# A change to a kernel

A Trainium2 kernel in raw Bass. Each change is traced through the code before it is run; then its result is given, and at the end why.

## The inputs

From the reference program:

~~~python
D_MODEL = 1024
BATCH = 1
SEQ = 1024
DEPTH = 1
N_MIXERS = 4
EPS = 1e-6
SB_HEADS = 16
SB_HEAD_DIM = D_MODEL // SB_HEADS
SB_WIDTH = SB_HEADS * SB_HEAD_DIM
SB_BLOCK = 128
HG_HEAD_DIM = 128
HG_WIDTH = D_MODEL
HG_HEADS = HG_WIDTH // HG_HEAD_DIM
HG_CHUNK = 64
M2_WIDTH = 2 * D_MODEL
M2_HEAD_DIM = 64
M2_HEADS = M2_WIDTH // M2_HEAD_DIM
M2_GROUPS = 8
M2_STATE = 128
M2_CONV = 4
M2_CHUNK = 128
M2_CONV_DIM = M2_WIDTH + 2 * M2_GROUPS * M2_STATE
M2_IN = M2_WIDTH + M2_CONV_DIM + M2_HEADS
RET_HEADS = 4
RET_QK_DIM = D_MODEL // RET_HEADS
RET_V_WIDTH = 2 * D_MODEL
RET_V_DIM = RET_V_WIDTH // RET_HEADS
RET_CHUNK = 128
RET_ROT_BASE = 10000.0
RET_IN = 2 * D_MODEL + 2 * RET_V_WIDTH
kernel_name = "hybrid_interleaved_sb_hgrn2_ssd_retention"
F32 = jnp.float32
_drawn_inputs = setup_inputs
def setup_inputs(seed: int = 0) -> dict:
    key = jax.random.key(seed)
    ks = jax.random.split(key, 24)
    nA, nB, nC, nD = (_layers_of(m) for m in range(N_MIXERS))
    def w(k, shape, fan_in):
        return jax.random.normal(k, shape, F32) * (fan_in ** -0.5)
    def gain(k, shape):
        return 1.0 + 0.02 * jax.random.normal(k, shape, F32)
    dt0 = jnp.exp(jax.random.uniform(ks[12], (nC, M2_HEADS), F32, math.log(1e-3), math.log(1e-1)))
    return {
        "x": jax.random.normal(ks[0], (BATCH, SEQ, D_MODEL), F32),
        "norm_g": gain(ks[1], (DEPTH, D_MODEL)),
        "sb_w_in": w(ks[2], (nA, D_MODEL, 4 * SB_WIDTH), D_MODEL),
        "sb_w_out": w(ks[3], (nA, SB_WIDTH, D_MODEL), SB_WIDTH),
        "hg_w_in": w(ks[4], (nB, D_MODEL, 4 * HG_WIDTH), D_MODEL),
        "hg_lb_logits": 0.5 * jax.random.normal(ks[5], (DEPTH, HG_WIDTH), F32),
        "hg_norm_g": gain(ks[6], (nB, HG_WIDTH)),
        "hg_w_out": w(ks[7], (nB, HG_WIDTH, D_MODEL), HG_WIDTH),
        "m2_w_in": w(ks[8], (nC, D_MODEL, M2_IN), D_MODEL),
        "m2_conv_w": w(ks[9], (nC, M2_CONV, M2_CONV_DIM), M2_CONV),
        "m2_conv_b": 0.02 * jax.random.normal(ks[10], (nC, M2_CONV_DIM), F32),
        "m2_dt_bias": dt0 + jnp.log(-jnp.expm1(-dt0)),
        "m2_a_log": jnp.log(jax.random.uniform(ks[13], (nC, M2_HEADS), F32, 1.0, 16.0)),
        "m2_d": gain(ks[14], (nC, M2_HEADS)),
        "m2_norm_g": gain(ks[15], (nC, M2_WIDTH)),
        "m2_w_out": w(ks[16], (nC, M2_WIDTH, D_MODEL), M2_WIDTH),
        "ret_w_in": w(ks[17], (nD, D_MODEL, RET_IN), D_MODEL),
        "ret_w_out": w(ks[18], (nD, RET_V_WIDTH, D_MODEL), RET_V_WIDTH),
        "final_g": gain(ks[19], (D_MODEL,)),
    }
def setup_inputs(seed=0):
    import zlib
    import numpy as np
    out = dict(_drawn_inputs(seed))
    spreads = {}
    factors = {'norm_g': 4.656, 'final_g': 2.838}
    for name, (base, spread) in spreads.items():
        noise = np.random.default_rng([zlib.crc32(name.encode()), seed]).standard_normal(out[name].shape)
        drawn = base * np.exp(spread * noise) if base else spread * noise
        out[name] = __import__('jax').numpy.asarray(drawn.astype(out[name].dtype))
    for name, factor in factors.items():
        out[name] = (out[name] * factor).astype(out[name].dtype)
    return out
~~~

## The kernel

This version passes the check below. Parts that the changes do not touch are left out, as marked.

~~~python
from contextlib import ExitStack
import concourse.bass as bass
from concourse import mybir
ALU = mybir.AluOpType
ACT = mybir.ActivationFunctionType
F32 = mybir.dt.float32
F32R = mybir.dt.float32r
U8 = mybir.dt.uint8
P = 128
D = 1024
S = 1024
HEADS = 16
HD = D // HEADS
PAIRS = HEADS // 2
KB = D // P
HALF = 512
GQ = HALF // P
SLOTS = 16
EPS = 1e-6
SCALE = HD ** -0.5
UNITS0 = 3
# ... lines 22 to 28 left out
        hh, grp = ((1, 1), (0, 0), (0, 1), (1, 0))[s // 4]
        blocks = (2 * (s % 4), 2 * (s % 4) + 1) if grp else (s % 4,)
# ... lines 31 to 36 left out
STEADY, LAST = plan(True), plan(False)
FIRST_SKIPS = 8
def t_base(p):
    if isinstance(p, int) and p == PAIRS:
        return t_base(PAIRS - 1) + T_PER_PAIR - 2
    return T_PER_PAIR * p + (2 - FIRST_SKIPS)
def av_base(p):
    return AV_PER_PAIR * p - FIRST_SKIPS
def is_last(p):
    return isinstance(p, int) and p == PAIRS - 1
def is_tail(p):
    return isinstance(p, int) and p == PAIRS
def is_first(p):
    return isinstance(p, int) and p == 0
def wait(eng, sem, value):
    if not isinstance(value, int) or value > 0:
        eng.wait_ge(sem, value)
# ... lines 54 to 71 left out
def evac_at(p, s):
# ... lines 73 to 77 left out
    if is_last(p):
        return ("g", s // 4 - 1, 2 * UNITS0 + 8 * p + s // 4 - 1) if s in (4, 8) else None
    return kind_of(p, s - 1), ((s - 1) % 4) // 2, number
def gate_at(p, s):
    evac = evac_at(p, s)
    if not evac or evac[0] != "g":
# ... lines 84 to 92 stand in the diff
EARLY = [(n, b) for n in [*range(PARTIAL_TILES), *ORDER[:BANKS]] for b in range(PAIRS - 1)]
EARLY_BY_SLOT = {(PAIRS - 1, s): n for s, n in zip(range(8, 16), (2, 2, 2, 1, 4, 3, 3, 3))}
EARLY_BY_SLOT |= {(PAIRS, s): 4 for s in range(5)}
X_COUNT = [sum(ORDER[m] >= PARTIAL_TILES for m in range(at % 4, at + 1, 4)) for at in range(2 * KB)]
PARTIAL_SLOTS = (11, 13)
WO_RING = 4
WO_BY_SLOT = {5: (0,), 6: (1,), 7: (2,), 8: (3,), 9: (4, 5), 10: (6,), 12: (7,)}
# ... lines 100 to 106 stand in the diff
        def sb(name, shape, dt=F32):
            return ctx.enter_context(nc.sbuf_tensor(name, shape, dt))
        def ps(name, shape, dt=F32):
            return ctx.enter_context(nc.psum_tensor(name, shape, dt))
# ... lines 111 to 119 stand in the diff
        stage = sb("stage", [P, 2, HALF])
        gate = sb("gate", [P, S])
        oT = sb("oT", [P, S])
        o_split = sb("o_split", [P, 2, HALF], F32R)
        ident = sb("ident", [P, P])
        restart = sb("restart", [P, S], U8)
        g_col = sb("g_col", [P, KB])
        ssq = sb("ssq", [P, 2 * KB])
        rstd = sb("rstd", [P, KB])
        mean_sq = sb("mean_sq", [P, KB])
        newton = sb("newton", [P, KB])
        eps_col = sb("eps_col", [P, 1])
# ... lines 132 to 155 stand in the diff
        x_squared = sem("x_squared")
# ... lines 157 to 165 stand in the diff
        w_hi = sem("w_hi")
        w_ready = sem("w_ready")
        proj_done = sem("proj_done")
        stage_ready = sem("stage_ready")
        qk_hi = sem("qk_hi")
        qk_split = sem("qk_split")
        gate_sig = sem("gate_sig")
        gate_ready = sem("gate_ready")
# ... lines 174 to 179 left out
        t_done = sem("t_done")
# ... lines 181 to 199 left out
        ssq_summed = sem("ssq_summed")
# ... lines 201 to 203 left out
        fg_loaded = sem("fg_loaded")
        out_ready = sem("out_ready")
# ... lines 206 to 212 stand in the diff
            eng.wait_ge(av_done, AV_PER_PAIR * (PAIRS - 1 + n // KB))
        def wo_lo_part(engine, n):
# ... lines 215 to 221 stand in the diff
            return [stage[:, 0, :], stage[:, 1, :]] if b % 2 else [oT[:, 0:HALF], oT[:, HALF:S]]
        def split_of(p, half):
            if is_tail(p):
# ... lines 225 to 232 stand in the diff
            with eng.Fori(0, (PAIRS - 2) // 2) as two:
                for odd in range(2):
# ... lines 235 to 241 left out
        def _(sp):
            wo_v = w_out.rearrange("(b p) n -> b p n", p=P)
            def load_w(n, half, buf, columns):
                wait(sp, w_ready, n - 1)
                sp.dma_start(w_raw[:, buf, :], w_in[bass.ds(columns, 1), half, :, :]
                             .rearrange("a p n -> (a p) n")).then_inc(w_loaded[buf], 16)
            def swap_k(p, par):
                sp.wait_ge(qk_split, 4 * p + 2)
                wait(sp, z_ready, SLOTS * p - SLOTS)
                for hh in range(2):
                    for to in range(2):
# ... lines 253 to 265 stand in the diff
            swap_k(0, 0)
            def slot(p, par, s):
                if s % 4 < 2 and not (isinstance(p, int) and p >= PAIRS - 1):
                    m = s // 4
                    columns = p + (2 * KB + 1, 1, 3 * KB, KB + 2)[m]
                    load_w(2 * (UNITS0 + 1 + m) + 8 * p + s % 4, s % 4, s % 4, columns)
# ... lines 272 to 321 left out
            for n in range(PARTIAL_TILES):
                sp.wait_ge(gate_ready, 2 * PAIRS - 1 + n)
                sp.dma_start(stage[:, n, :], x[n * P:(n + 1) * P, 0:HALF]).then_inc(xs_loaded[n], 16)
            sp.wait_ge(proj_done, 2 * UNITS0 + 8 * (PAIRS - 1) + 2)
            for b in range(PAIRS - 1):
                load_o(1, b)
            def load_x(n):
                wait(sp, y_sum, n - 3)
                if n == 0:
                    sp.wait_ge(t_done, t_base(PAIRS))
# ... lines 332 to 338 stand in the diff
            sp.wait_ge(a_ready, SLOTS * PAIRS)
            sp.dma_start(rest[:, 1, 0:S], final_g.rearrange("(a n) -> a n", a=1).to_broadcast([P, S])
# ... lines 341 to 350 left out
        def _(pe):
            def project(ring, bank, half, b):
                for n, (wl, hl) in enumerate(((0, 0), (0, 1), (1, 0))):
                    mm = nc.tensor.matmul(bank[:, :], w_split[:, ring, wl, b, :],
                                          hT[:, hl, b, half * HALF:(half + 1) * HALF],
                                          start=(b == 0 and n == 0), stop=(b == KB - 1 and n == 2))
                return mm
            def transpose_v(t_index, t_bank, half_index, buf):
                pe.wait_ge(stage_ready, half_index + 1)
                wait(pe, t_lo, t_index - 1)
                for b in range(GQ):
# ... lines 362 to 396 stand in the diff
                at = ORDER.index(n)
                partial = n < PARTIAL_TILES and b < PAIRS - 1
                last = PAIRS - 2 if partial else KB - 1
                first = PAIRS - 1 if n < PARTIAL_TILES and not partial else 0
                if n == 0 and partial or n == ORDER[0] and b == KB - 1 or n == KB:
                    pe.wait_ge(wo_ready, n // KB * KB + b + 1)
                if n in (0, GQ) and b < PAIRS - 1:
                    pe.wait_ge(o_loaded[n // GQ][b], 32)
# ... lines 405 to 419 left out
                if partial and b == last:
                    mm.then_inc(partial_done, 1)
                return mm
            def scores(p, par, s):
                hh, i = s // 8, s % 8
                width = P * (i + 1)
                if s == 0:
# ... lines 427 to 433 stand in the diff
                    c0, c1 = max(c, first), min(c + HALF, first + max(width, 2 * P))
                    for swapped in (False, True):
                        mm = nc.tensor.matmul(z[:, c0:c1], q, k_of(par, hh, swapped)[:, c0 - first:c1 - first],
                                              start=not swapped, stop=swapped)
                mm.then_inc(z_ready, 1)
            def project_part(p, s):
                half, b0, b1 = proj_part(p, s)
                unit = 0 if is_last(p) else s // 4
# ... lines 442 to 448 stand in the diff
                    mm.then_inc(proj_done, 1)
            def slot(p, par, s):
                q_late = is_first(p) and s == 0
# ... lines 452 to 464 left out
                for t, av, ahh, grp, j in av_at(p, s):
# ... lines 466 to 471 left out
                    for hl in range(2):
# ... lines 473 to 477 left out
                        mm = nc.tensor.matmul(o_ps[:, c:HALF], v_of(apar)[:, j, 2 * ahh:2 * ahh + 2, :]
                                              .rearrange("p x d -> p (x d)"), moving,
                                              start=(j == 0 and hl == 0),
                                              stop=(j == GQ * (grp + 1) - 1 and hl == 1))
                    mm.then_inc(av_done, 1)
                for t, av, thh, grp, j in units_at(p, s):
                    wait(pe, t_lo, t_base(p) + t - 1)
                    if j == 0:
# ... lines 486 to 492 stand in the diff
                project_out(*early.pop(0))
            for n in ORDER:
                for b in range(PAIRS - 1 if n in [*ORDER[:BANKS], *range(PARTIAL_TILES)] else 0, KB):
                    mm = project_out(n, b)
# ... lines 497 to 567 stand in the diff
                nc.scalar.activation(w_split[:, ring, 0, 4 * part:4 * part + 4, :],
                                     w_raw[:, part, :].rearrange("p (b n) -> p b n", b=4), ACT.Copy
                                     ).then_inc(w_hi, 1)
            act.wait_ge(w_hi, 2 * UNITS0 + 2)
            def slot(p, par, s):
# ... lines 573 to 592 stand in the diff
                    wait(act, o_gated, number - 1)
                    nc.scalar.activation(gate[:, half * HALF:(half + 1) * HALF], stage[:, half, :],
                                         ACT.Sigmoid).then_inc(gate_sig, 1)
                if s % 4 == 1 and av_at(p, s - 1) and (not is_tail(p) or s < 9):
                    _, av, ohh, grp, _ = av_at(p, s - 1)[-1]
                    act.wait_ge(av_done, av_base(p) + av + 1)
                    if ohh == 0:
                        wait(act, o_lo, 2 * p - 1 + grp)
# ... lines 601 to 604 left out
                for t, av, _, grp, j in (units_at(p, s - 1) if s else av_at(p, 0)):
# ... lines 606 to 609 left out
                    nc.scalar.activation(to, t_ps[t % 2][:, rel * P:HALF], ACT.Copy).then_inc(t_hi, 1)
                if s in (2, 6) and not is_first(p):
                    half = s // 4
                    act.wait_ge(o_gated, 2 * p - 1 + half)
                    if not is_tail(p):
                        wait(act, o_stored, 64 * (p - 1) + 32 * half)
                    nc.scalar.activation(split_of(p, half)[0], oT[:, half * HALF:(half + 1) * HALF],
                                         ACT.Copy).then_inc(o_hi, 1)
# ... lines 618 to 629 stand in the diff
                    v_hi(1 - par, s // 8, t_base(p) + t, t % 2)
                if s % 4 in (1, 2) and not is_last(p):
                    split_hi_w((UNITS0 + 1 + s // 4) % 2, s % 4 - 1, UNITS0 + 4 * p + s // 4 + 1)
                if is_last(p):
# ... lines 634 to 638 left out
            for at, n in enumerate(ORDER):
                act.wait_ge(y_sum, at + 1)
                wait(act, y_squared, at)
                nc.scalar.activation(rest[:, 0, 0:HALF], y_of(n), ACT.Square, accum_out=ssq[:, n:n + 1]
# ... lines 643 to 649 stand in the diff
                                         ).then_inc(out_ready_act, 1)
                    act.wait_ge(out_ready_act, b + 1)
                    act.dma_start(out[b * P:(b + 1) * P, 0:HALF], out_of(b)[0]).then_inc(stored[b % 2], 16)
                    if b < KB - 1:
                        act.wait_ge(out_ready, b + 1)
                        act.dma_start(out[b * P:(b + 1) * P, HALF:S], out_of(b)[1]).then_inc(stored[b % 2], 16)
# ... lines 656 to 658 left out
        def _(dve):
# ... lines 660 to 668 stand in the diff
                dve.wait_ge(rstd_ready, 5 * n + 1)
                nc.vector.tensor_tensor(t, r, r, ALU.mult).then_inc(rstd_ready, 1)
                dve.wait_ge(rstd_ready, 5 * n + 2)
                nc.vector.tensor_tensor(t, t, m, ALU.mult).then_inc(rstd_ready, 1)
                dve.wait_ge(rstd_ready, 5 * n + 3)
                nc.vector.tensor_scalar(t, t, -0.5, 1.5, ALU.mult, ALU.add).then_inc(rstd_ready, 1)
                dve.wait_ge(rstd_ready, 5 * n + 4)
# ... lines 676 to 732 stand in the diff
                for hh in range(2):
                    rows = slice(HD * hh, HD * hh + HD)
                    other = slice(HD - HD * hh, 2 * HD - HD * hh)
                    to = q_of(par, hh) if kind == "q" else k_of(par, hh, False)
                    last = nc.vector.tensor_tensor(to[other, cols], stage[rows, buf, :],
                                                   to[rows, cols].bitcast(F32), ALU.subtract)
                last.then_inc(qk_split, 1)
            def v_lo(par, half, t_index, t_bank):
                dve.wait_ge(t_hi, t_index + 1)
                blocks = slice(GQ * half, GQ * half + GQ)
                nc.vector.tensor_tensor(v_of(par)[:, blocks, 1:3, :],
# ... lines 744 to 764 stand in the diff
            def slot(p, par, s):
# ... lines 766 to 771 stand in the diff
                    half, number = gate_at(p, s)
                    dve.wait_ge(gate_sig, number + 1)
                    cols = slice(half * HALF, (half + 1) * HALF)
                    nc.vector.tensor_tensor(gate[:, cols], stage[:, half, :], gate[:, cols], ALU.mult
                                            ).then_inc(gate_ready, 1)
                if s % 4 == 1 and av_at(p, s - 1) and (not is_tail(p) or s < 9):
                    _, _, ohh, grp, _ = av_at(p, s - 1)[-1]
# ... lines 779 to 826 left out
            for at, n in enumerate(ORDER):
# ... lines 828 to 830 left out
                if n >= KB:
                    if b == 0:
                        dve.wait_ge(fg_loaded, 16)
                    wait(dve, stored[b % 2], 32 * (b // 2))
                    dve.wait_ge(y_sum, at)
                    weigh(b, 0)
                dve.wait_ge(y_done, at + 1)
                if n < PARTIAL_TILES:
# ... lines 839 to 845 stand in the diff
                                        ).then_inc(y_sum, 1)
                if n < KB:
                    continue
                dve.wait_ge(y_sum, at + 1)
                weigh(b, 1)
                dve.wait_ge(y_squared, n + 1)
# ... lines 852 to 864 stand in the diff
                                    pattern=[[-1, P]], channel_multiplier=1).then_inc(consts_ready, 1)
            nc.gpsimd.memset(restart[:, 0:S - P], 0)
            pool.wait_ge(consts_ready, 2)
            nc.gpsimd.tensor_copy(restart[:, S - P:S], ident[:, :]).then_inc(restart_ready, 1)
            def lo_w(n, ring, part):
                pool.wait_ge(w_hi, n + 1)
# ... lines 871 to 877 stand in the diff
                    half = s // 4
                    pool.wait_ge(o_summed, 4 * p - 1 + half)
                    pool.wait_ge(gate_ready, 2 * p - 1 + half)
                    cols = slice(half * HALF, (half + 1) * HALF)
                    nc.gpsimd.tensor_tensor(oT[:, cols], oT[:, cols], gate[:, cols], ALU.mult
                                            ).then_inc(o_gated, 1)
                if is_tail(p):
# ... lines 885 to 891 stand in the diff
                pool.wait_ge(scan_done, SLOTS * p + s + 1)
                nc.gpsimd.tensor_tensor(a, a, rest[:, s % 2, S + 1 - width:S + 1], ALU.mult
                                        ).then_inc(a_ready, 1)
                if s % 2 and not is_last(p):
                    part = s % 4 // 2
# ... lines 897 to 901 left out
def kernel(**inputs):
    import numpy as _np
    import concourse.bacc as _bacc
    from concourse.bass_utils import run_bass_kernel_spmd as _run
# ... lines 906 to 911 stand in the diff
        "w_out": inputs["sb_w_out"].reshape(D, D),
        "final_g": inputs["final_g"].reshape(D),
    }
# ... lines 915 to 920 stand in the diff
~~~

## The check

Each version is built for the chip and then run in the instruction-level simulator with its race detector on. The run must end, and the outputs must be finite and agree with the reference within bounds. A version can fail by a data race, a semaphore race, a deadlock, NaN or inf, wrong values, a read of memory that it has not written, or a refusal by the build. The simulator fills memory that was never written with NaN and refuses most reads of bytes that still belong to an earlier tile. The race detector takes semaphore waits and drains, with what follows from them, as order. Queue order serves between TensorE's matmuls and transposes, except in the row-tile case below; on another engine it does not order a compute instruction's write after an earlier compute instruction's read, whatever the distance. It also counts as data races, when nothing orders them, two engines on one PSUM bank and 32-partition quadrant, reads included; two matmuls from different row tiles of one tiling mode into one bank and quadrant; and two Pool instructions in which different Q7 cores both read or both write the same 16 partitions, the cores being counted from each operand's start partition. A wait on an engine's compute instruction covers its earlier compute instructions. Most reads of SBUF or PSUM bytes last written under another tensor's name are refused, padding included.

## Change 1, to the kernel above

~~~diff
--- before.py
+++ after.py
@@ -84,9 +84,8 @@
         return None
     return evac[1], 2 * p - 1 if s == 0 else 2 * p + evac[1]
 PROLOGUE = (("k", 0), ("v", 0), ("k", 1), ("v", 1), ("q", 0), ("q", 1))
-X_ACT, X_DVE = (3, 6, 7), (0, 1, 2, 4, 5)
-X_SCALED = [(1, X_ACT.index(b) + 1) if b in X_ACT else (0, X_DVE.index(b) + 1) for b in range(KB)]
-WARM_UP = 34
+HI_THEN_SQUARES = (0, 0, 1, 0, 1, 0, 1, 4, 0, 1, 0, 1, 0, 1, 0, 1)
+WARM_UP = 12
 BANKS = 5
 PARTIAL_TILES = 2
 ORDER = [*range(PARTIAL_TILES, KB), *range(PARTIAL_TILES), *range(KB, 2 * KB)]
@@ -100,7 +99,7 @@
 WO_BY_TILE = {0: (0, 1), 1: (2,), 2: (3,), 3: (4,), 4: (5,), 5: (6, 7)}
 def z_offset(i):
     return 2 * P if P * (i + 1) == HALF + P else 0
-def stick_breaking_layer(nc, x, norm_g, w_in, w_out, final_g, out):
+def stick_breaking_layer(nc, x, x_t, norm_g, w_in, w_out, final_g, out):
     o_hi_dram = nc.dram_tensor("o_hi_scratch", [PAIRS, P, S], F32).ap()
     o_lo_dram = nc.dram_tensor("o_lo_scratch", [PAIRS, P, S], F32).ap()
     with ExitStack() as ctx:
@@ -111,9 +110,13 @@
         def sem(name):
             return ctx.enter_context(nc.semaphore(name))
         hT = sb("hT", [P, 2, KB, S], F32R)
-        arena = sb("arena", [P, 2, 4, 2 * S], F32R)
+        with nc.sbuf_tensor("x_cols", [P, 2, KB, HALF], F32) as x_cols:
+            pass
+        arena = [sb("arena1", [P, 4, 2 * S], F32R), sb("arena0", [P, 4, 2 * S], F32R)][::-1]
         w_raw = sb("w_raw", [P, 2, HALF])
-        a_g = [sb("a_group0", [P, GQ, HALF]), sb("a_group1", [P, GQ, S])]
+        a_tri = sb("a_tri", [P, P * KB * (KB + 1) // 2])
+        token_scale = sb("token_scale", [P, S])
+        ones = sb("ones", [P, 1])
         rest = sb("rest", [P, 2, S + 1])
         aT = sb("aT", [P, 2, 2, HALF], F32R)
         aT_pad = sb("aT_pad", [P, 2, 2 * P], F32R)
@@ -132,24 +135,27 @@
         with nc.sbuf_tensor("w_split", [P, 2, 2, KB, P], F32R) as w_split:
             pass
         wo_raw = sb("wo_raw", [P, WO_RING, HALF])
-        x_blocks = ([a_g[1][:, b, :] for b in range(4)]
-                    + [a_g[0][:, 2 * b:2 * b + 2, :].rearrange("p a n -> p (a n)") for b in range(2)]
-                    + [rest[:, b, 0:S] for b in range(2)])
+        def a_of(i):
+            return a_tri[:, P * i * (i + 1) // 2:P * (i + 1) * (i + 2) // 2]
+        def x_raw(n):
+            return x_cols[:, n // KB, n % KB, :]
+        squares = [oT[:, 0:HALF], oT[:, HALF:S], gate[:, 0:HALF], gate[:, HALF:S]]
         def q_of(par, hh):
-            return arena[:, par, 0, hh * S:(hh + 1) * S]
+            return arena[par][:, 0, hh * S:(hh + 1) * S]
         def k_of(par, hh, swapped):
-            return arena[:, par, 2 if swapped else 1, hh * S:(hh + 1) * S]
+            return arena[par][:, 2 if swapped else 1, hh * S:(hh + 1) * S]
         def v_of(par):
-            return arena[:, par, 3, :].rearrange("p (b x d) -> p b x d", b=KB, x=4)
+            return arena[par][:, 3, :].rearrange("p (b x d) -> p b x d", b=KB, x=4)
         def w_out_of(half, hl):
-            return arena[:, half, 2 * hl:2 * hl + 2, :].rearrange("p a (b n) -> p (a b) n", n=HALF)
+            return arena[half][:, 2 * hl:2 * hl + 2, :].rearrange("p a (b n) -> p (a b) n", n=HALF)
         z_ps = [ps(f"z_ps{b}", [P, S]) for b in range(2)]
         t_ps = [ps(f"t_ps{b}", [P, HALF]) for b in range(2)]
         proj_ps = ps("proj_ps", [P, HALF])
         o_ps = ps("o_ps", [P, HALF])
         z_banks = [z[:, c:c + HALF] for z in z_ps for c in (0, HALF)]
         y_banks = [proj_ps] + z_banks
-        x_loaded = [sem(f"x_loaded{b}") for b in range(KB)]
+        first_banks = [proj_ps, o_ps] + z_banks
+        x_loaded = [sem(f"x_loaded{n}") for n in range(2 * KB)]
         g_loaded = sem("g_loaded")
         consts_ready = sem("consts_ready")
         restart_ready = sem("restart_ready")
@@ -157,9 +163,11 @@
         mean_ready = sem("mean_ready")
         root_ready = sem("root_ready")
         rstd_ready = sem("rstd_ready")
-        x_scaled = sem("x_scaled")
-        x_scaled_act = sem("x_scaled_act")
-        xt_done = sem("xt_done")
+        squares_added = sem("squares_added")
+        ssq_done = sem("ssq_done")
+        scale_done = sem("scale_done")
+        scale_ready = sem("scale_ready")
+        eps_ready = sem("eps_ready")
         xt_hi = sem("xt_hi")
         xt_lo = sem("xt_lo")
         w_loaded = [sem(f"w_loaded{b}") for b in range(2)]
@@ -206,7 +214,6 @@
         out_ready_act = sem("out_ready_act")
         stored = [sem(f"stored{b}") for b in range(2)]
         table_loaded = sem("table_loaded")
-        x_squared_dve = sem("x_squared_dve")
         block = ctx.enter_context(nc.Block())
         def wait_wo(eng, n):
             eng.wait_ge(wo_loaded[n % WO_RING], 16 * (n // WO_RING + 1))
@@ -215,7 +222,8 @@
             engine.tensor_tensor(w_out_of(n // KB, 1)[:, n % KB, :], wo_raw[:, n % WO_RING, :],
                                  w_out_of(n // KB, 0)[:, n % KB, :].bitcast(F32), ALU.subtract
                                  ).then_inc(wo_ready, 1)
-        y_half = a_g[1][:, :, :].rearrange("p a (b n) -> p (a b) n", b=2)
+        y_half = a_tri[:, 0:KB * HALF].rearrange("p (b n) -> p b n", b=KB)
+        x_rest = [w_raw[:, 0, :], w_raw[:, 1, :], o_split[:, 0, :].bitcast(F32), o_split[:, 1, :].bitcast(F32)]
         def y_of(n):
             return y_half[:, n, :] if n < KB else gate[:, (n % 2) * HALF:(n % 2 + 1) * HALF]
         def out_of(b):
@@ -225,8 +233,9 @@
                 cols = slice(half * HALF, (half + 1) * HALF)
                 return hT[:, 0, PAIRS - 1, cols], hT[:, 1, PAIRS - 1, cols]
             return o_split[:, 0, :], o_split[:, 1, :]
-        def load_x_block(eng, b):
-            eng.dma_start(x_blocks[b], x[b * P:(b + 1) * P, :]).then_inc(x_loaded[b], 16)
+        def load_x_block(eng, n):
+            half, b = n // KB, n % KB
+            eng.dma_start(x_raw(n), x_t[b, :, half * HALF:(half + 1) * HALF]).then_inc(x_loaded[n], 16)
         def over_pairs(eng, slot, last_slot=6):
             for s in range(SLOTS):
                 slot(0, 0, s)
@@ -253,13 +262,14 @@
                         sp.dma_start(k_of(par, hh, True)[HD * to:HD * to + HD, :].bitcast(F32),
                                      k_of(par, hh, False)[HD * (1 - to):HD * (1 - to) + HD, :].bitcast(F32)
                                      ).then_inc(k_swapped, 16)
-            for b in (1, 3):
-                load_x_block(sp, b)
             kinds = (1, 2, 0)
             for n in range(2 * UNITS0):
                 load_w(n, n % 2, n % 2, kinds[n // 2] * KB)
-                if n == 1:
-                    for b in (5, 7):
+                if n < 2:
+                    for b in range(4 * n + 1, 4 * n + 5, 2):
+                        load_x_block(sp, b)
+                if n == 3:
+                    for b in range(KB, 2 * KB):
                         load_x_block(sp, b)
             for half in range(2):
                 load_w(2 * UNITS0 + half, half, half, KB + 1)
@@ -332,7 +342,7 @@
                 if ORDER[n] < PARTIAL_TILES:
                     return
                 b, nh = ORDER[n] % KB, ORDER[n] // KB
-                sp.dma_start(a_g[0][:, n % 4, :], x[b * P:(b + 1) * P, nh * HALF:(nh + 1) * HALF]
+                sp.dma_start(x_rest[n % 4], x[b * P:(b + 1) * P, nh * HALF:(nh + 1) * HALF]
                              ).then_inc(xr_loaded[n % 4], 16)
             for n in range(KB, KB + WO_RING):
                 load_wo(n)
@@ -362,35 +372,40 @@
                     last = nc.tensor.transpose(t_ps[t_bank][:, b * P:(b + 1) * P],
                                                stage[:, buf, b * P:(b + 1) * P], ident[:, :])
                 last.then_inc(t_done, 1)
-            def transpose_x(n):
-                half, b = n // KB, n % KB
-                wait(pe, xt_lo, n - 3)
-                for i in range(4):
-                    scaled, count = X_SCALED[4 * half + i]
-                    pe.wait_ge((x_scaled, x_scaled_act)[scaled], count)
-                    last = nc.tensor.transpose(z_banks[n % 4][:, i * P:(i + 1) * P],
-                                               x_blocks[4 * half + i][:, b * P:(b + 1) * P], ident[:, :])
-                last.then_inc(xt_done, 1)
+            def sum_squares(half):
+                pe.wait_ge(squares_added, (KB - 1) * (half + 1))
+                for i in range(GQ):
+                    last = nc.tensor.matmul(t_ps[half][:, i:i + 1], rest[:, half, i * P:(i + 1) * P], ones[:, :],
+                                            start=True, stop=True)
+                last.then_inc(ssq_done, 1)
+            def spread_scale(half):
+                pe.wait_ge(rstd_ready, 5 * half + 5)
+                for i in range(GQ):
+                    b = GQ * half + i
+                    last = nc.tensor.transpose(t_ps[half][:, i * P:(i + 1) * P],
+                                               rstd[:, b:b + 1].to_broadcast([P, P]), ident[:, :])
+                last.then_inc(scale_done, 1)
             pe.wait_ge(consts_ready, 2)
-            pe.wait_ge(x_squared, 1)
             for n in range(WARM_UP):
                 nc.tensor.transpose(z_banks[0][:, 0:P], ident[:, :], ident[:, :])
-            for n in range(4):
-                transpose_x(n)
             for h, (kind, half) in enumerate(PROLOGUE):
                 unit = "kvq".index(kind)
-                wait(pe, stage_ready, h - 1)
+                if h == 4:
+                    transpose_v(0, 0, 1, 1)
                 for b in range(KB):
                     pe.wait_ge(xt_lo, KB * half + b + 1)
                     pe.wait_ge(w_ready, 2 * unit + b // 4 + 1)
-                    mm = project(unit % 2, (proj_ps, o_ps)[h % 2], half, b)
-                    if h == 0 and b < 4:
-                        transpose_x(b + 4)
-                    if h == 1:
-                        transpose_x(KB + b)
+                    mm = project(unit % 2, first_banks[h], half, b)
+                    if b == 3 and h == 2:
+                        spread_scale(0)
+                    if b == 3 and h == 3:
+                        sum_squares(1)
                 mm.then_inc(proj_done, 1)
-                if h in (2, 4):
-                    transpose_v(h // 2 - 1, h // 2 - 1, h - 1, 1)
+                if h == 1:
+                    sum_squares(0)
+                if h == 3:
+                    spread_scale(1)
+            transpose_v(1, 1, 3, 1)
             early = list(EARLY)
             def project_out(n, b):
                 nh, tokens = n // KB, slice((n % KB) * P, (n % KB + 1) * P)
@@ -427,7 +442,7 @@
                     pe.wait_ge(qk_split, 4 * p + 4)
                     pe.wait_ge(k_swapped, 64 * p + 64)
                     if is_first(p):
-                        pe.wait_ge(xt_lo, 2 * KB)
+                        pe.wait_ge(stage_ready, 2 * UNITS0)
                 wait(pe, beta_ready, SLOTS * p + s - 1)
                 z, q, first = z_ps[s % 2], q_of(par, hh)[:, i * P:(i + 1) * P], z_offset(i)
                 for c in range(0, first + width, HALF):
@@ -442,7 +457,7 @@
                 if half == 0:
                     pe.wait_ge(w_ready, 2 * UNITS0 + 8 * p + 2 * unit + b0 // 4 + 1)
                 if b0 == 0:
-                    pe.wait_ge(stage_ready, 2 * UNITS0 + 8 * p + 2 * unit + half - (is_first(p) and s == 0))
+                    pe.wait_ge(stage_ready, 1 if is_first(p) and s == 0 else 2 * UNITS0 + 8 * p + 2 * unit + half)
                 for b in range(b0, b1 + 1):
                     mm = project((UNITS0 + unit) % 2, proj_ps, half, b)
                 if b1 == KB - 1:
@@ -486,7 +501,7 @@
                         pe.wait_ge(a_ready, SLOTS * p + (0 if s < 4 else 4 * (s // 4)))
                     for i2 in range(max(0, j - GQ * grp), GQ):
                         last = nc.tensor.transpose(t_ps[t % 2][:, i2 * P:(i2 + 1) * P],
-                                                   a_g[grp][:, i2, j * P:(j + 1) * P], ident[:, :])
+                                                   a_of(GQ * grp + i2)[:, j * P:(j + 1) * P], ident[:, :])
                     last.then_inc(t_done, 1)
             over_pairs(pe, slot, 4)
             while early:
@@ -497,71 +512,64 @@
                 mm.then_inc(y_done, 1)
         @block.scalar
         def _(act):
+            act.dma_start(g_col[:, :], norm_g).then_inc(g_loaded, 16)
             for b in range(0, KB, 2):
                 load_x_block(act, b)
-            act.wait_ge(consts_ready, 2)
-            def root(cols, ready, count):
+            act.wait_ge(eps_ready, 1)
+            def root(cols, sums, ready, count):
                 act.wait_ge(ready, count)
-                nc.scalar.activation(rstd[:, cols], ssq[:, cols], ACT.Sqrt, scale=1.0 / D,
+                nc.scalar.activation(rstd[:, cols], sums, ACT.Sqrt, scale=1.0 / D,
                                      bias=eps_col[:, :]).then_inc(root_ready, 1)
             nc.scalar.activation(newton[:, 0:1], eps_col[:, :], ACT.Sqrt).then_inc(table_loaded, 1)
-            def square_x(n, b):
-                act.wait_ge(x_loaded[b], 16)
-                wait(act, x_squared, n)
-                nc.scalar.activation(oT[:, :], x_blocks[b], ACT.Square,
-                                     accum_out=ssq[:, b:b + 1]).then_inc(x_squared, 1)
+            def square_x(n):
+                act.wait_ge(x_loaded[n], 16)
+                if n >= 4:
+                    half, b = (n - 4) // KB, (n - 4) % KB
+                    act.wait_ge(squares_added, (KB - 1) * half + max(b, 1))
+                nc.scalar.activation(squares[n % 4], x_raw(n), ACT.Square).then_inc(x_squared, 1)
             def hi_x(n):
                 half, b = n // KB, n % KB
-                act.wait_ge(xt_done, n + 1)
-                nc.scalar.activation(hT[:, 0, b, half * HALF:(half + 1) * HALF], z_banks[n % 4][:, :],
+                act.wait_ge(x_loaded[n], 16)
+                nc.scalar.activation(hT[:, 0, b, half * HALF:(half + 1) * HALF], x_raw(n),
                                      ACT.Copy, scale=g_col[:, b:b + 1]).then_inc(xt_hi, 1)
-            square_x(0, 0)
-            square_x(1, 2)
-            act.wait_ge(x_squared_dve, 2)
-            root(slice(0, 4), x_squared, 2)
-            square_x(2, 4)
-            def scale_x(blocks):
-                for b in blocks:
-                    nc.scalar.activation(x_blocks[b], x_blocks[b], ACT.Copy, scale=rstd[:, b:b + 1]
-                                         ).then_inc(x_scaled_act, 1)
-            act.wait_ge(rstd_ready, 5)
-            scale_x(X_ACT[:1])
+            def scale_half(half):
+                act.wait_ge(scale_done, half + 1)
+                nc.scalar.activation(token_scale[:, half * HALF:(half + 1) * HALF], t_ps[half][:, :], ACT.Copy
+                                     ).then_inc(scale_ready, 1)
             act.wait_ge(g_loaded, 16)
-            for n in range(KB):
+            squared = 0
+            for n in range(2 * KB):
                 hi_x(n)
-                if n in (3, 4):
-                    square_x(n, n + 3)
-                if n == 5:
-                    act.wait_ge(x_squared_dve, 3)
-                    root(slice(4, 8), x_squared, 5)
-            act.wait_ge(rstd_ready, 10)
-            scale_x(X_ACT[1:])
+                for _ in range(HI_THEN_SQUARES[n]):
+                    square_x(squared)
+                    squared += 1
+                if n == KB + 4:
+                    root(slice(0, GQ), t_ps[0][:, 0:GQ], ssq_done, 1)
+            scale_half(0)
+            while squared < 2 * KB:
+                square_x(squared)
+                squared += 1
             def v_hi(par, half, t_index, t_bank):
                 act.wait_ge(t_done, t_index + 1)
                 nc.scalar.activation(v_of(par)[:, GQ * half:GQ * half + GQ, 0:4:3, :],
                                      t_ps[t_bank][:, :].rearrange("p (b x d) -> p b x d", b=GQ, x=2),
                                      ACT.Copy).then_inc(t_hi, 1)
-            def to_stage(bank, h, buf):
-                act.wait_ge(proj_done, h + 1)
-                nc.scalar.activation(stage[:, buf, :], bank[:, :], ACT.Copy).then_inc(stage_ready, 1)
-            for h, (kind, half) in enumerate(PROLOGUE):
-                if h in (2, 4):
-                    act.wait_ge(qk_split, h // 2)
-                if h in (3, 5):
-                    act.wait_ge(t_done, h // 2)
-                to_stage((proj_ps, o_ps)[h % 2], h, h % 2)
-                if h == 0:
-                    for n in range(KB, 2 * KB):
-                        hi_x(n)
-                if h in (3, 5):
-                    v_hi(0, h // 2 - 1, h // 2 - 1, h // 2 - 1)
-            def heads_hi(kind, par, half):
+            def heads_hi(kind, par, half, buf):
                 cols = slice(half * HALF, (half + 1) * HALF)
                 for hh in range(2):
                     rows = slice(HD * hh, HD * hh + HD)
                     to = q_of(par, hh) if kind == "q" else k_of(par, hh, False)
-                    last = nc.scalar.activation(to[rows, cols], stage[rows, half, :], ACT.Copy)
+                    last = nc.scalar.activation(to[rows, cols], stage[rows, buf, :], ACT.Copy)
                 last.then_inc(qk_hi, 1)
+            for h, (kind, half) in enumerate(PROLOGUE):
+                if kind in "kq":
+                    act.wait_ge(stage_ready, h + 1)
+                    heads_hi(kind, 0, half, 0 if kind == "k" else half)
+                if h == 0:
+                    root(slice(GQ, KB), t_ps[1][:, 0:GQ], ssq_done, 2)
+                    scale_half(1)
+                if h in (3, 5):
+                    v_hi(0, h // 2 - 1, h // 2 - 1, h // 2 - 1)
             def split_hi_w(ring, part, unit):
                 act.wait_ge(proj_done, 2 * unit - 2)
                 act.wait_ge(w_loaded[part], 16 * unit + 16)
@@ -573,20 +581,9 @@
                 evac = evac_at(p, s)
                 if evac:
                     kind, half, h = evac
-                    if kind == "g" and (s == 0 or not is_last(p)):
-                        act.wait_ge(qk_split, 4 * p + (4 if s == 0 else 7 + half))
-                    elif kind == "v":
-                        act.wait_ge(qk_split, 4 * p + 5 + half)
-                    elif kind == "q":
-                        act.wait_ge(t_done, t_base(p) + STEADY[8 if half else 6][0] + 1)
-                    elif is_first(p):
-                        act.wait_ge(qk_split, 3 + half)
-                    else:
-                        act.wait_ge(gate_ready, 2 * p - 1 + half)
-                    to_stage(proj_ps, h, half)
                     if kind in "kq":
                         act.wait_ge(stage_ready, h + 1)
-                        heads_hi(kind, 1 - par, half)
+                        heads_hi(kind, 1 - par, half, half)
                 if gate_at(p, s):
                     half, number = gate_at(p, s)
                     act.wait_ge(stage_ready, evac[2] + 1)
@@ -618,12 +615,12 @@
                 if is_tail(p):
                     return
                 hh, i = s // 8, s % 8
-                width, grp, first = P * (i + 1), i // GQ, z_offset(i)
+                width, first = P * (i + 1), z_offset(i)
                 act.wait_ge(z_ready, SLOTS * p + s + 1)
                 wait(act, a_ready, SLOTS * p + s - 1)
                 nc.scalar.activation(rest[:, s % 2, S - width:S], z_ps[s % 2][:, first:first + width], ACT.Sigmoid,
                                      scale=-SCALE).then_inc(rest_ready, 1)
-                nc.scalar.activation(a_g[grp][:, i % GQ, 0:width], z_ps[s % 2][:, first:first + width], ACT.Sigmoid,
+                nc.scalar.activation(a_of(i), z_ps[s % 2][:, first:first + width], ACT.Sigmoid,
                                      scale=SCALE).then_inc(beta_ready, 1)
                 if v_t_at(p, s) is not None:
                     t = v_t_at(p, s)
@@ -643,7 +640,7 @@
                                      ).then_inc(y_squared, 1)
                 if n >= KB:
                     b = n - KB
-                    root(slice(b, b + 1), ssq_summed, b + 1)
+                    root(slice(b, b + 1), ssq[:, b:b + 1], ssq_summed, b + 1)
                     act.wait_ge(y_weighted, 2 * b + 1)
                     act.wait_ge(rstd_ready, 5 * (b + 3))
                     nc.scalar.activation(out_of(b)[0], out_of(b)[0], ACT.Copy, scale=rstd[:, b:b + 1]
@@ -660,9 +657,9 @@
             def split_hi_w(ring, part):
                 nc.vector.tensor_copy(w_split[:, ring, 0, 4 * part:4 * part + 4, :],
                                       w_raw[:, part, :].rearrange("p (b n) -> p b n", b=4)).then_inc(w_hi, 1)
-            def rsqrt(cols, n):
+            def rsqrt(cols, sums, n):
                 r, m, t = rstd[:, cols], mean_sq[:, cols], newton[:, cols]
-                nc.vector.tensor_scalar(m, ssq[:, cols], 1.0 / D, EPS, ALU.mult, ALU.add).then_inc(mean_ready, 1)
+                nc.vector.tensor_scalar(m, sums, 1.0 / D, EPS, ALU.mult, ALU.add).then_inc(mean_ready, 1)
                 dve.wait_ge(root_ready, n + 1)
                 nc.vector.reciprocal(r, r).then_inc(rstd_ready, 1)
                 dve.wait_ge(mean_ready, n + 1)
@@ -676,57 +673,19 @@
                 nc.vector.tensor_tensor(r, r, t, ALU.mult).then_inc(rstd_ready, 1)
                 dve.wait_ge(rstd_ready, 5 * n + 5)
             nc.vector.memset(aT_pad[:, :, 0:P].bitcast(F32), 0.0)
-            nc.vector.memset(eps_col[:, :], EPS)
+            nc.vector.memset(eps_col[:, :], EPS).then_inc(eps_ready, 1)
+            nc.vector.memset(ones[:, :], 1.0)
             nc.vector.memset(rest[:, :, S:S + 1], 0.0).then_inc(consts_ready, 1)
-            def square_x(n, b):
-                dve.wait_ge(x_loaded[b], 16)
-                wait(dve, x_squared_dve, n)
-                nc.vector.tensor_tensor_reduce(gate[:, :], x_blocks[b], x_blocks[b], 1.0, 0.0, ALU.mult, ALU.add,
-                                               ssq[:, b:b + 1]).then_inc(x_squared_dve, 1)
-            def scale_x(blocks):
-                for b in blocks:
-                    nc.vector.tensor_scalar(x_blocks[b], x_blocks[b], rstd[:, b:b + 1], None,
-                                            ALU.mult).then_inc(x_scaled, 1)
             def lo_x(n):
                 half, b = n // KB, n % KB
                 cols = slice(half * HALF, (half + 1) * HALF)
                 dve.wait_ge(xt_hi, n + 1)
-                nc.vector.scalar_tensor_tensor(hT[:, 1, b, cols], z_banks[n % 4][:, :], g_col[:, b:b + 1],
+                nc.vector.scalar_tensor_tensor(hT[:, 1, b, cols], x_raw(n), g_col[:, b:b + 1],
                                                hT[:, 0, b, cols].bitcast(F32), ALU.mult, ALU.subtract
                                                ).then_inc(xt_lo, 1)
             def next_w(n):
                 dve.wait_ge(w_loaded[n % 2], 16 * (n // 2 + 1))
                 split_hi_w((n // 2) % 2, n % 2)
-            square_x(0, 1)
-            square_x(1, 3)
-            dve.wait_ge(table_loaded, 1)
-            dve.wait_ge(x_squared_dve, 2)
-            dve.wait_ge(x_squared, 2)
-            rsqrt(slice(0, 4), 0)
-            scale_x(X_DVE[:3])
-            next_w(0)
-            next_w(1)
-            dve.wait_ge(g_loaded, 16)
-            for n in range(KB):
-                lo_x(n)
-                if n == 2:
-                    square_x(2, 5)
-                    next_w(2)
-                if n == 3:
-                    next_w(3)
-                if n == 6:
-                    dve.wait_ge(x_squared, 5)
-                    dve.wait_ge(x_squared_dve, 3)
-                    rsqrt(slice(4, 8), 1)
-            scale_x(X_DVE[3:])
-            def heads_hi(kind, par, half, h, buf):
-                dve.wait_ge(stage_ready, h + 1)
-                cols = slice(half * HALF, (half + 1) * HALF)
-                for hh in range(2):
-                    rows = slice(HD * hh, HD * hh + HD)
-                    to = q_of(par, hh) if kind == "q" else k_of(par, hh, False)
-                    last = nc.vector.tensor_copy(to[rows, cols], stage[rows, buf, :])
-                last.then_inc(qk_hi, 1)
             def heads_lo(kind, par, half, buf, count):
                 dve.wait_ge(qk_hi, count)
                 cols = slice(half * HALF, (half + 1) * HALF)
@@ -744,21 +703,53 @@
                                         t_ps[t_bank][:, :].rearrange("p (b x d) -> p b x d", b=GQ, x=2),
                                         v_of(par)[:, blocks, 0:4:3, :].bitcast(F32), ALU.subtract
                                         ).then_inc(t_lo, 1)
+            def lo_w(n):
+                dve.wait_ge(w_hi, n + 1)
+                to, part = w_split[:, (n // 2) % 2, :, 4 * (n % 2):4 * (n % 2) + 4, :], n % 2
+                nc.vector.tensor_tensor(to[:, 1], w_raw[:, part, :].rearrange("p (b n) -> p b n", b=4),
+                                        to[:, 0].bitcast(F32), ALU.subtract).then_inc(w_ready, 1)
+            def to_stage(bank, h, half, buf):
+                dve.wait_ge(proj_done, h + 1)
+                nc.vector.tensor_tensor(stage[:, buf, :], bank[:, :], token_scale[:, half * HALF:(half + 1) * HALF],
+                                        ALU.mult).then_inc(stage_ready, 1)
+            def split_w(n):
+                next_w(n)
+                lo_w(n)
+            dve.wait_ge(g_loaded, 16)
+            split_w(0)
+            for n in range(KB):
+                lo_x(n)
+                if n == 2:
+                    split_w(1)
+            split_w(2)
+            split_w(3)
             for n in range(KB, 2 * KB):
+                if n == KB + 5:
+                    dve.wait_ge(table_loaded, 1)
+                    dve.wait_ge(root_ready, 1)
+                    rsqrt(slice(0, GQ), t_ps[0][:, 0:GQ], 0)
                 lo_x(n)
-                if n == KB + 2:
-                    heads_hi("k", 0, 0, 0, 0)
-                    heads_lo("k", 0, 0, 0, 1)
             for h, (kind, half) in enumerate(PROLOGUE):
-                if h in (2, 4, 5):
-                    heads_hi(kind, 0, half, h, h % 2)
-                    heads_lo(kind, 0, half, h % 2, {2: 2, 4: 3, 5: 4}[h])
+                dve.wait_ge(scale_ready, half + 1)
+                if h in (2, 4):
+                    dve.wait_ge(qk_split, h // 2)
+                if h in (3, 5):
+                    dve.wait_ge(t_done, h // 2)
+                to_stage(first_banks[h], h, half, h % 2)
+                if kind in "kq":
+                    heads_lo(kind, 0, half, h % 2, {0: 1, 2: 2, 4: 3, 5: 4}[h])
+                if h == 1:
+                    for n in (4, 5):
+                        dve.wait_ge(proj_done, 3)
+                        next_w(n)
+                    dve.wait_ge(root_ready, 2)
+                    rsqrt(slice(GQ, KB), t_ps[1][:, 0:GQ], 1)
+                if h == 3:
+                    for n in (6, 7):
+                        dve.wait_ge(proj_done, 4)
+                        next_w(n)
                 if h in (3, 5):
                     v_lo(0, h // 2 - 1, h // 2 - 1, h // 2 - 1)
-                if h in (2, 3):
-                    dve.wait_ge(proj_done, h + 1)
-                    next_w(2 * h)
-                    next_w(2 * h + 1)
             def wo_hi_part(n):
                 wait_wo(dve, n)
                 nc.vector.tensor_copy(w_out_of(n // KB, 0)[:, n % KB, :], wo_raw[:, n % WO_RING, :]).then_inc(wo_hi, 1)
@@ -766,6 +757,17 @@
                 evac = evac_at(p, s)
                 if evac:
                     kind, half, h = evac
+                    if kind == "g" and (s == 0 or not is_last(p)):
+                        dve.wait_ge(qk_split, 4 * p + (4 if s == 0 else 7 + half))
+                    elif kind == "v":
+                        dve.wait_ge(qk_split, 4 * p + 5 + half)
+                    elif kind == "q":
+                        dve.wait_ge(t_done, t_base(p) + STEADY[8 if half else 6][0] + 1)
+                    elif is_first(p):
+                        dve.wait_ge(qk_split, 3 + half)
+                    else:
+                        dve.wait_ge(gate_ready, 2 * p - 1 + half)
+                    to_stage(proj_ps, h, half, half)
                     if kind in "kq":
                         heads_lo(kind, 1 - par, half, half, 4 * p + 5 + half + (2 if kind == "q" else 0))
                 if gate_at(p, s):
@@ -839,7 +841,7 @@
                     addend = stage[:, n, :]
                 else:
                     dve.wait_ge(xr_loaded[at % 4], 16 * X_COUNT[at])
-                    addend = a_g[0][:, at % 4, :]
+                    addend = x_rest[at % 4]
                 if n >= KB:
                     wait(dve, y_squared, n - 1)
                 nc.vector.tensor_tensor(y_of(n), y_banks[at % BANKS][:, :], addend, ALU.add
@@ -852,13 +854,12 @@
                 nc.vector.tensor_tensor(ssq[:, b:b + 1], ssq[:, b:b + 1], ssq[:, n:n + 1], ALU.add
                                         ).then_inc(ssq_summed, 1)
                 dve.wait_ge(ssq_summed, b + 1)
-                rsqrt(slice(b, b + 1), 2 + b)
+                rsqrt(slice(b, b + 1), ssq[:, b:b + 1], 2 + b)
                 dve.wait_ge(y_weighted, 2 * b + 2)
                 nc.vector.tensor_scalar(out_of(b)[1], out_of(b)[1], rstd[:, b:b + 1], None,
                                         ALU.mult).then_inc(out_ready, 1)
         @block.gpsimd
         def _(pool):
-            pool.dma_start(g_col[:, :], norm_g).then_inc(g_loaded, 16)
             nc.gpsimd.memset(ident[:, :], 0.0).then_inc(zeros_ready, 1)
             pool.wait_ge(zeros_ready, 1)
             nc.gpsimd.affine_select(out=ident[:, :], in_=ident[:, :], compare_op=ALU.not_equal, fill=1.0, base=0,
@@ -871,7 +872,18 @@
                 to = w_split[:, ring, :, 4 * part:4 * part + 4, :]
                 nc.gpsimd.tensor_tensor(to[:, 1], w_raw[:, part, :].rearrange("p (b n) -> p b n", b=4),
                                         to[:, 0].bitcast(F32), ALU.subtract).then_inc(w_ready, 1)
-            for n in range(2 * UNITS0 + 2):
+            def add_square(half, b):
+                n = KB * half + b
+                pool.wait_ge(x_squared, n + 1)
+                total = rest[:, half, 0:HALF]
+                other = squares[(n - 1) % 4] if b == 1 else total
+                if b > 1:
+                    pool.wait_ge(squares_added, (KB - 1) * half + b - 1)
+                nc.gpsimd.tensor_tensor(total, other, squares[n % 4], ALU.add).then_inc(squares_added, 1)
+            for half in range(2):
+                for b in range(1, KB):
+                    add_square(half, b)
+            for n in range(4, 2 * UNITS0 + 2):
                 lo_w(n, (n // 2) % 2, n % 2)
             def slot(p, par, s):
                 if s in (1, 5) and not is_first(p):
@@ -885,7 +897,7 @@
                     return
                 i = s % 8
                 width = P * (i + 1)
-                a = a_g[i // GQ][:, i % GQ, 0:width]
+                a = a_of(i)
                 if is_first(p) and s == 0:
                     pool.wait_ge(consts_ready, 2)
                 pool.wait_ge(beta_ready, SLOTS * p + s + 1)
@@ -906,6 +918,7 @@
     nc = _bacc.Bacc("TRN2", target_bir_lowering=False, num_devices=1)
     arrays = {
         "x": inputs["x"].reshape(S, D),
+        "x_t": inputs["x"].reshape(S, D).T.reshape(KB, P, S),
         "norm_g": inputs["norm_g"].reshape(KB, P).T,
         "w_in": inputs["sb_w_in"].reshape(2, GQ, P, 4 * KB, P).transpose(3, 0, 2, 1, 4)
                                  .reshape(4 * KB, 2, P, HALF),
@@ -915,6 +928,6 @@
     arrays = {name: _np.ascontiguousarray(a) for name, a in arrays.items()}
     aps = {name: nc.dram_tensor(name, a.shape, F32, kind="ExternalInput").ap() for name, a in arrays.items()}
     out = nc.dram_tensor("out", [S, D], F32, kind="ExternalOutput").ap()
-    stick_breaking_layer(nc, aps["x"], aps["norm_g"], aps["w_in"], aps["w_out"], aps["final_g"], out)
+    stick_breaking_layer(nc, aps["x"], aps["x_t"], aps["norm_g"], aps["w_in"], aps["w_out"], aps["final_g"], out)
     r = _run(nc, [arrays], core_ids=[0])
     return r.results[0]["out"].reshape(1, S, D)
~~~

### Trace

1. The hunks in order.
   - Constants: `X_SCALED` goes, `HI_THEN_SQUARES` comes, `WARM_UP` is 12.
   - A new argument, `x_t`.
   - SBUF: `x_cols` is allocated and released under `arena1`; `arena` is split in two; `a_g` becomes `a_tri`; `token_scale` and `ones` are added.
   - Helpers: `a_of`, `x_raw`, `squares`, `first_banks`, and 16 `x_loaded` semaphores.
   - Semaphores: `squares_added`, `ssq_done`, `scale_done`, `scale_ready`, `eps_ready` are in; `x_scaled`, `x_scaled_act`, `xt_done`, `x_squared_dve` are out.
   - `y_half` moves to `a_tri`; residual loads go to `x_rest` (`w_raw`, `o_split`).
   - SP: reordered x loads.
   - PE: `sum_squares`, `spread_scale`, six banks in the prologue, changed `stage_ready` waits.
   - ACT: squares, hi parts and `scale_half`; no more `to_stage`.
   - DVE: low weight parts 0 to 3, `to_stage` with a multiply, `rsqrt` on PSUM sums.
   - Pool: `add_square`, and `lo_w` from 4.

2. Space. `a_g` took 8 + 16 = 24 KiB. `a_tri` takes 128·36·4 = 18 KiB, `token_scale` 4 KiB, `ones` a few bytes. The arena stays 64 KiB, so use shrinks. `x_cols` is 2·8·512·4 = 32 KiB, exactly `arena1`. The `[::-1]` gives `arena[0]` = arena0, so the prologue's par 0 never touches `x_cols`.

3. The mathematics. `x_t[b]` has features on partitions and tokens along the row. Pool sums squares over b, and `matmul(t_ps[half][:, i:i+1], rest[...], ones)` sums over partitions, giving one sum per token in column i. `rstd[:, b:b+1].to_broadcast([P, P])` transposed has out[f, t] = rstd[t], the layout `token_scale` needs. `hT` holds x·g only, and every bank evacuation multiplies by `token_scale` of its token half, in prologue and slots alike. K, v, q and gate therefore all carry the factor once. Residual loads still come from `x`.

4. Square counts. `HI_THEN_SQUARES` sums to 3 + 4 = 7 through n=7 and 11 in total; the `while` does the other five. Square 4 reuses buffer 0 and waits `squares_added` 1, square 7 waits 3, square 12 waits 7 + 1 = 8, square 15 waits 7 + 3 = 10. Add b=1 consumes squares 0 and 1, so `max(b, 1)` is right. Pool waits on its own previous add before reading `total`. At ACT n=7 the burst is squares 3 to 6, and Pool needs only earlier squares. No cycle here.

5. Does the first root deadlock? ACT n=12 waits `ssq_done` 1. PE issues that after h=1, needing `xt_lo` 8, `w_ready` 4 and `squares_added` 7. Square 7 is issued after n=9, before n=12. DVE supplies w 0 to 3 before `lo_x(8)`; SP's `load_w(3)` needs `w_ready` 2, given by `split_w(1)` after `lo_x(2)`, whose x blocks 0 to 2 were already queued. DVE at n=13 waits `root_ready` 1, and PE h=2 at b=3 needs only `xt_lo` 12, then `rstd_ready` 5. The chain moves.

6. Second half. DVE h=0 stages and waits `qk_hi` 1; ACT h=0 gives it before its `root`. DVE h=1 waits `proj_done` 3, splits w 4 and 5, then waits `root_ready` 2. PE h=3 runs `sum_squares(1)` without anything from DVE after h=1, so `ssq_done` reaches 2. `rstd_ready` 10 then frees `spread_scale(1)`, then `scale_half(1)`, and DVE h=2 goes on. DVE h=3 waits `t_done` 1, from PE at the head of h=4. Its `next_w(6)` needs `load_w(6)`, hence `w_ready` 5, which Pool gives after `w_hi` 5. At h=5 DVE waits `t_done` 2; PE issues `transpose_v(1,1,3,1)` after its h=5 and needs `stage_ready` 4. No circular wait.

7. PSUM conflicts. ACT root and DVE `rsqrt` both read `t_ps[half]`; `root_ready` separates them. PE's `spread_scale` overwrites the bank after `rstd_ready` 5 or 10, by which time DVE had waited `mean_ready`. `transpose_v(0…)` writes `t_ps[0]` after `stage_ready` 2, which DVE increments after `scale_ready` 1; `transpose_v(1…)` follows `stage_ready` 4, after `scale_ready` 2. The four one-column sums each use `start=True`; the Trainium skill's PSUM page says this clears bits, not data, and no column is accumulated later.

8. Bank reuse. Slot 0 projects into `proj_ps` after `stage_ready` 1, and only h=0 used that bank. Scores wait `stage_ready` 6, so `z_ps` halves from h=2 to 5 have been read, and `o_ps` too. Dropping the `xt_lo` 16 wait is harmless: PE met it at h=5.

9. Two engines on one semaphore. `w_ready` takes 1 to 4 from DVE and the rest from Pool. Pool's first increment follows `w_hi` 5, from DVE's `next_w(4)`, issued after `lo_w(3)`; a wait on an engine's compute instruction covers its earlier compute instructions. Ring 0 is overwritten after `proj_done` 3, ring 1 after 4: correct for units k and v.

10. `arena1` written over `x_cols`. The first writer is ACT's `heads_hi("k", 1, …)` in pair 0. It waits `stage_ready`, after DVE's sixteen `lo_x`, each of which waited `xt_hi`. ACT's last square read goes `x_squared` 16, `squares_added` 14, `ssq_done` 2, and ACT waited on that. SP's swap follows `qk_split`. Reads as arena come after writes as arena.

11. Slot `stage` writes now on DVE. k waits `gate_ready` or the prologue's `qk_split`, v waits k's split, q waits the v transpose, g waits q's split, or `gate_ready` at s=4 and s=8 of the last pair. ACT's reads are covered because `heads_lo` waited `qk_hi` and the gate product waited `gate_sig`. DVE's new `proj_done` wait at slot s needs a projection issued at s−1 on PE. ACT's k writes inherit PE order through `stage_ready`.

12. Tail buffers. `x_rest[0:2]` is `w_raw`, last read by Pool's `lo_w` in pair 6; `t_done` at `t_base(PAIRS)` follows pair 7's `a_ready`, so it is covered. `x_rest[2:4]` is `o_split`, whose last use is the store of pair 6. SP must have that store before the `load_o` reads of the same scratch, issued earlier on SP; the wait itself is in left-out lines. `y_half` spans columns 0 to 4095 of 4608, and writes follow `y_done`, after every transpose.

13. Smaller accesses. `ones` is set before DVE's `consts_ready` increment. `eps_ready` covers `eps_col`, and `table_loaded` still protects `newton`. `oT`, `gate` and `rest` are released by `squares_added` through `ssq_done`. `a_of(i)` is written full width before transposes with j ≤ i.

14. Weighing up: no fault was found on the printed lines. The riskiest new access is the `o_split` residual load, whose closing wait is only inferred from `load_o`; next is `x_cols` under `arena1`, closed by `act.wait_ge(stage_ready, h + 1)`. The forecast is that the version passes.

Verdict before the run: it passes the check (chance of passing: 82 in 100).

### Result

The version passed the check. It also gave the right result on a Trainium2 chip.

## Why change 1 passed

A near version failed with a data race:

~~~text
PsumBankConflict: PSUM bank conflict (core 0): Activation READ(t_ps0) and the earlier DVE READ(t_ps0) both use PSUM bank 4, partitions 0-31, and nothing orders them: the earlier instruction is DVE instruction #26 and engine Activation is only synchronized with DVE instructions through #20.
[cut]
~~~

From that version to this one:

~~~diff
--- before.py
+++ after.py
@@ -727,5 +727,5 @@
                 if n == KB + 5:
                     dve.wait_ge(table_loaded, 1)
-                    dve.wait_ge(ssq_done, 1)
+                    dve.wait_ge(root_ready, 1)
                     rsqrt(slice(0, GQ), t_ps[0][:, 0:GQ], 0)
                 lo_x(n)
@@ -743,5 +743,5 @@
                         dve.wait_ge(proj_done, 3)
                         next_w(n)
-                    dve.wait_ge(ssq_done, 2)
+                    dve.wait_ge(root_ready, 2)
                     rsqrt(slice(GQ, KB), t_ps[1][:, 0:GQ], 1)
                 if h == 3:
~~~

The easiest place to break is the first `rsqrt`, where ACT and DVE both read `t_ps[0][:, 0:GQ]`. ACT's `root` takes the square root of those sums, and DVE's `tensor_scalar(m, sums, ...)` reads the same columns. The `dve.wait_ge(root_ready, n + 1)` inside `rsqrt` comes after that `tensor_scalar`, so it cannot order the read.

The line that holds is `dve.wait_ge(root_ready, 1)` before the call. `root_ready` is incremented by ACT's own activation, so its PSUM read is over before DVE's begins. `root_ready` 2 does the same for `t_ps[1]`.

The near version waited on `ssq_done` there, which shows only that PE had finished the sums. Both engines were then free to read together. Its message names Activation READ and DVE READ of `t_ps0`, bank 4, unordered, with ACT synchronized only through DVE instruction #20 and the DVE read at #26. Counted from the first memset, DVE's 26th instruction is the `tensor_scalar` of the first `rsqrt` and its 20th is `lo_w(3)`, which PE had waited on through `w_ready` 4, so the pair is ACT's `root` and DVE's `tensor_scalar`.

The rule, that two engines on one PSUM bank and quadrant conflict even when both read, comes from the check and the message. The Trainium skill's PSUM page says the same of the chip. The `t_ps[1]` pair has the same form; the message shown does not name it.

The trace in hindsight. Step 7 decided it: it saw ACT `root` and DVE `rsqrt` on the same bank and closed the pair with `root_ready`. It did not say that the wait inside `rsqrt` comes too late, so that only the wait before the call serves. Step 14 ranked the `o_split` load and `x_cols` as riskier; the near run points at the bank of step 7. Step 12 rested on left-out lines for the store of pair 6 from `o_split`. The simulator pass settles that doubt for the race detector, and the chip run gave the right result.

To carry over. When a change makes two engines read sums directly from one PSUM bank, check that, before its own first PSUM read, the second reader has a wait that shows the first reader's read over, directly or through other engines, and not merely that the producer has finished.
